# A change to a kernel

A Trainium2 kernel in Tile for eight cores. Each change is traced through the code before it is run; then its result is given, and at the end why.

## The inputs

From the reference program:

~~~python
D_MODEL = 1024
BATCH = 1
SEQ = 256
DEPTH = 2
GRID_W = 64
CTX_LEN = 256
HEAD_DIM = 64
N_HEADS_A = 8
N_KV_A = 2
N_HEADS_B = 8
N_KV_B = 2
BRANCH_WIDTH = 512
CONV_K = 3
WINDOW = 128
Q_BLOCK = 128
N_BRANCH = 3
N_EXPERTS = 16
EXPERT_HIDDEN = 1024
CAPACITY_FACTOR = 2
ROPE_BASE = 10000.0
EPS = 1e-6
NEG_INF = -1e30
KV_A = N_KV_A * HEAD_DIM
KV_B = N_KV_B * HEAD_DIM
KV_END = 2 * KV_A + 2 * KV_B
OFF_QA = KV_END
OFF_QB = OFF_QA + N_HEADS_A * HEAD_DIM
OFF_CONV = OFF_QB + N_HEADS_B * HEAD_DIM
OFF_GATE = OFF_CONV + 3 * BRANCH_WIDTH
PROJ_WIDTH = OFF_GATE + N_BRANCH * D_MODEL
kernel_name = "hybrid_parallel_gqa_window_shortconv_ecmoe_dit"
_drawn_inputs = setup_float32
def setup_float32(seed: int = 0) -> dict:
    key = jax.random.key(0)
    ks = jax.random.split(key, 22)
    D = D_MODEL
    def nrm(k, shape, scale):
        return jax.random.normal(k, shape, jnp.float32) * scale
    return {
        "x": nrm(ks[0], (BATCH, SEQ, D), 1.0),
        "c": nrm(ks[1], (BATCH, D), 1.0),
        "ctx": nrm(ks[2], (BATCH, CTX_LEN, D), 1.0),
        "c_ctx": nrm(ks[3], (D,), 1.0),
        "w_ada": nrm(ks[4], (DEPTH, D, 6 * D), 0.5 * D ** -0.5),
        "b_ada": nrm(ks[5], (DEPTH, 6 * D), 0.02),
        "g_mix": 1.0 + nrm(ks[6], (DEPTH, D), 0.02),
        "g_ffn": 1.0 + nrm(ks[7], (DEPTH, D), 0.02),
        "w_in": nrm(ks[8], (DEPTH, D, PROJ_WIDTH), D ** -0.5),
        "qg_a": 1.0 + nrm(ks[9], (DEPTH, HEAD_DIM), 0.02),
        "kg_a": 1.0 + nrm(ks[10], (DEPTH, HEAD_DIM), 0.02),
        "qg_b": 1.0 + nrm(ks[11], (DEPTH, HEAD_DIM), 0.02),
        "kg_b": 1.0 + nrm(ks[12], (DEPTH, HEAD_DIM), 0.02),
        "sink_b": nrm(ks[13], (DEPTH, N_HEADS_B), 0.5),
        "conv_w": nrm(ks[14], (DEPTH, CONV_K, BRANCH_WIDTH), CONV_K ** -0.5),
        "w_branch": nrm(ks[15], (DEPTH, N_BRANCH, BRANCH_WIDTH, D), BRANCH_WIDTH ** -0.5),
        "w_out": nrm(ks[16], (DEPTH, D, D), D ** -0.5),
        "w_router": nrm(ks[17], (DEPTH, D, N_EXPERTS), D ** -0.5),
        "w_e_gate": nrm(ks[18], (DEPTH, N_EXPERTS, D, EXPERT_HIDDEN), D ** -0.5),
        "w_e_up": nrm(ks[19], (DEPTH, N_EXPERTS, D, EXPERT_HIDDEN), D ** -0.5),
        "w_e_down": nrm(ks[20], (DEPTH, N_EXPERTS, EXPERT_HIDDEN, D), EXPERT_HIDDEN ** -0.5),
    }
def setup_float32(seed=0):
    import zlib
    import numpy as np
    out = dict(_drawn_inputs(seed))
    spreads = {}
    factors = {'ctx': 2.706,
     'g_mix': 4.532,
     'g_ffn': 6.314,
     'qg_a': 22.165,
     'kg_a': 23.655,
     'qg_b': 27.698,
     'kg_b': 31.77,
     'sink_b': 8.0}
    for name, (base, spread) in spreads.items():
        noise = np.random.default_rng([zlib.crc32(name.encode()), seed]).standard_normal(out[name].shape)
        drawn = base * np.exp(spread * noise) if base else spread * noise
        out[name] = __import__('jax').numpy.asarray(drawn.astype(out[name].dtype))
    for name, factor in factors.items():
        out[name] = (out[name] * factor).astype(out[name].dtype)
    return out
def setup_inputs():
    return {k: jnp.asarray(v).astype(jnp.bfloat16) for k, v in setup_float32(0).items()}
~~~

## The kernel

This version passes the check below. Parts that the changes do not touch are left out, as marked.

~~~python
import ml_dtypes
import numpy as np
import concourse.bass as bass
from concourse import mybir
BF = mybir.dt.bfloat16
F16 = mybir.dt.float16
F32 = mybir.dt.float32
ALU = mybir.AluOpType
ACT = mybir.ActivationFunctionType
AX = mybir.AxisListType
EIGHT = ("core_a", "core_b", "hbm")
EPS = 1e-6
# ... lines 13 to 18 left out
R1 = 22.0
# ... lines 20 to 37 left out
def _tables():
    t = {}
    eye = np.eye(128, dtype=np.float32)
    blk = np.zeros((128, 128), np.float32)
# ... lines 42 to 79 left out
def kernel(tc, ins, outs):
    nc = tc.nc
    V, S, G, PE, SY = nc.vector, nc.scalar, nc.gpsimd, nc.tensor, nc.sync
# ... lines 83 to 85 left out
    ET = mybir.EngineType
    with (
        tc.sbuf_pool(name="per", bufs=1) as per,
        tc.sbuf_pool(name="wx", bufs=NSLOT) as wxp,
# ... lines 90 to 96 stand in the diff
        def lbank(shape, dt=F32):
            return pp.tile(shape, dt, name="lo", tag="lo", bufs=2)
        def P(shape, dt, name):
# ... lines 100 to 102 left out
        hold = []
        bulk = []
        def release(us, after=None):
            if after is not None:
                hold.append(after)
            while bulk and us > 0:
                cost, fn = bulk.pop(0)
                fn()
                us -= cost
        def later(out, in_, cost):
            bulk.append((cost, lambda: wdma(out, in_, cost)))
        def wdma(out, in_, cost=0.79):
# ... lines 115 to 121 left out
            paced.append((i, cost))
            while hold:
                tc.add_manual_dep(i.ins, hold.pop().ins.name, DEP, reason="hold")
            return i
        cT = P([128, 2], BF, "cT")
        S.dma_start(out=cT[:, 0:1], in_=ins["c"].rearrange("a d -> d a"))
        SY.dma_start(out=cT[:, 1:2], in_=ins["c_ctx"][:].unsqueeze(1))
        identb = P([128, 128], BF, "identb")
        S.dma_start(out=identb[:], in_=T["idb"][:, :])
# ... lines 131 to 137 stand in the diff
        xin = wk.tile([128, 4, 128], BF, name="xin", tag="mg")
        SY.dma_start(out=xin[:, 0:2, :], in_=ins["x"][0].rearrange("(i p) d -> p i d", p=128))
        SY.dma_start(out=xin[:, 2:4, :], in_=ins["ctx"][0].rearrange("(i p) d -> p i d", p=128))
        SY.dma_start(out=wa[0][0][:, 0:2048], in_=ins["w_ada"][0][:, 0:2048])
        mask = P([128, 2, 256], BF, "mask")
        gml = P([128, 2, 2], BF, "gml")
        SY.dma_start(out=gml[:, :, 0], in_=ins["g_mix"].rearrange("l d -> d l"))
        bad = P([128, 12], BF, "bad")
        SY.dma_start(out=bad[:], in_=ins["b_ada"].rearrange("l (v s d) -> s d (l v)", v=6, s=8)[bass.ds(pid, 1)].squeeze(0))
        w_in = ins["w_in"]
        def alloc_mixer(l):
            w = {}
            w["q"] = wwp.tile([128, 8, 128], BF, name="wq")
            w["k"] = wwp.tile([128, 8, 64], BF, name="wkk")
            w["v"] = wwp.tile([128, 8, 64], BF, name="wv")
            w["cv"] = wwp.tile([128, 3, 8, 64], BF, name="wcv")
            w["g"] = wwp.tile([128, 3, 8, 128], BF, name="wg")
            w["b"] = wwp.tile([128, 2, 4, 128], BF, name="wb")
            w["c"] = wwp.tile([128, 8, 128], BF, name="wc")
            w["o"] = wwp.tile([128, 8, 128], BF, name="wo")
            return w
        def mixer_qkv(l, w, f):
            wl = w_in[l].rearrange("(k p) f -> p k f", p=128)
            kc = (pid // 4) * 256 + ((pid // 2) % 2) * 64
            f(w["q"][:], wl[:, :, bass.ds(512 + pid * 128, 128)], 1.46)
            f(w["k"][:], wl[:, :, bass.ds(kc, 64)], 0.73)
            f(w["v"][:], wl[:, :, bass.ds(kc + 128, 64)], 0.73)
        def mixer_rest(l, w):
            wl = w_in[l].rearrange("(k p) f -> p k f", p=128)
            for j in (1, 2, 0):
                later(w["cv"][:, j], wl[:, :, bass.ds(1536 + 512 * j + pid * 64, 64)], 0.73)
            for j in (2, 0, 1):
                later(w["g"][:, j], wl[:, :, bass.ds(3072 + 1024 * j + pid * 128, 128)], 1.46)
            wb = ins["w_branch"][l]
            for hf in range(2):
                later(w["c"][hf * 64:(hf + 1) * 64], wb[2].rearrange("(R p) f -> p R f", p=64)[:, :, bass.ds(pid * 128, 128)], 0.73)
            for j in range(2):
                later(w["b"][:, j], wb[j].rearrange("(R p) f -> p R f", p=128)[:, :, bass.ds(pid * 128, 128)], 0.73)
            later(w["o"][:], ins["w_out"][l].rearrange("(R p) f -> p R f", p=128)[:, :, bass.ds(pid * 128, 128)], 1.46)
# ... lines 177 to 179 left out
        ident16, blk, rot_f, cos_t, sin_t = t16[:, 0:128], t16[:, 128:256], t16[:, 256:384], t16[:, 384:640], t16[:, 640:896]
        pc = P([128, 387], F32, "pc")
        core, jcol, ident32 = pc[:, 0:2], pc[:, 2:3], pc[:, 259:387]
        own = [pc[0:32, 3:131], pc[0:16, 131:259]]
# ... lines 184 to 186 left out
        sel = [selt[:, 0:8], selt[0:16, 8:16]]
# ... lines 188 to 196 left out
        def late_loads():
            G.dma_start(out=mask[:], in_=T["maskb"][bass.ds(pidg // 4, 1)].squeeze(0).rearrange("p (a b) -> p a b", a=2))
            G.dma_start(out=sinkr[:], in_=ins["sink_b"].rearrange("l (g h) -> g l h", h=2)[bass.ds(pidg % 4, 1)].broadcast_to([128, 2, 2]))
            for hf in range(2):
                G.dma_start(out=cvw[hf * 64:(hf + 1) * 64], in_=ins["conv_w"].rearrange("l j d -> d l j"))
            G.dma_start(out=gml[:, :, 1], in_=ins["g_ffn"].rearrange("l d -> d l"))
            G.dma_start(out=wr[:], in_=ins["w_router"].rearrange("l d e -> d l e"))
# ... lines 204 to 209 stand in the diff
                    later(wa[l][i][:, o:o + 1024], ins["w_ada"][l][:, c0 + h * 1024:c0 + (h + 1) * 1024], 0.78)
        onesb = P([128, 1], BF, "onesb")
        G.memset(onesb[:], 1.0)
# ... lines 213 to 231 left out
        lall = [r8(lbuf, 100), r8(lbuf, 50)]
        x2all = [xbuf[:], r8(xbuf[:].rearrange("p R f -> p (R f)"), 256)]
        fall = mbuf[:, 0:4].rearrange("p R f -> p (R f)").bitcast(BF).rearrange("p (i R d) -> p i R d", i=2, R=8)
        shared = [mA, mB[0], mB[1], shr, shr2, ss8, xbuf, obuf, cbuf, mbuf]
        with tc.collective(replica_groups=[list(range(8))], shared_outs=[b[:] for b in shared], sems=NSEM) as cc:
            sems = iter(cc.sems)
            def xchg(dst, src, **kw):
                s = next(sems)
                cc.remote_dma_broadcast_einops(dst, src, remote_sem=s, **kw)
                cc.wait_inc(s, 16, acquire=[dst])
# ... lines 242 to 244 left out
            xres = P([128, 512], F32, "xres")
# ... lines 246 to 255 left out
            def send_ss2(a, b_, sq):
                n = b_ - a
                bs = bank([128, 512])
# ... lines 259 to 291 left out
            def mk_rstd(rstd, a, b_):
                br = bank([128, 512])
                PE.matmul(br[:, 0:b_ - a], ones8[:], ss8[:, a:b_], start=True, stop=True)
                S.activation(rstd[:, a:b_], br[:, 0:b_ - a], ACT.Ln, bias=eps[:])
                S.activation(rstd[:, a:b_], rstd[:, a:b_], ACT.Exp, scale=-0.5)
# ... lines 297 to 309 left out
            own16 = P([32, 2, 128], F16, "own16")
# ... lines 311 to 348 left out
            def ada_units(l):
                m0, n = ((16, 32), (0, 48))[l]
                pB = wk.tile([128, 48, 4], F32, name="pB", tag="rq", bufs=2)
                b = lbank([128, 48, 4])
                for m in range(n):
                    PE.matmul(b[:, m, :], wac(l, m0 + m), s4[:], start=True, stop=True)
                    if m == n - 1:
                        V.tensor_copy(pB[:, 0:n, :], b[:, 0:n, :])
                        xchg(mB[l][:], pB[:, 0:n].rearrange("p (v s) c -> p v s c", s=8), rearrange="R p v S c -> S p R v c")
                    if m % 8 == 7:
                        yield
            shp = P([128, 2, 3], F32, "shp")
            def ada_fold(l):
                if l == 0:
                    fold(mod[:, 2:6, :], mB[0], 4, 2)
                    V.tensor_copy(shp[:, :, 0], mod[:, 3, :])
                    xchg(shr[:, :, :, 0], shp[:, :, 0], repeat="R p c -> S p R c")
                else:
                    fold(mod[:, 6:12, :], mB[1], 6, 6)
                    V.tensor_copy(shp[:, :, 1], mod[:, 6, :])
                    V.tensor_copy(shp[:, :, 2], mod[:, 9, :])
                    xchg(shr2[:], shp[:, :, 1:3], repeat="R p c i -> S p R c i")
                    mkgain(g1, 1, 0)
                V.tensor_scalar(out=gt1h[:, l, :], in0=mod[:, l * 6 + 2, :], scalar1=0.5, scalar2=None, op0=ALU.mult)
                mkgain(g2, l, 1)
            def warm(n, after=None):
                b = lbank([128, 512])
                for _ in range(n):
                    i = PE.matmul(b[:], ident16, t16[:, 0:512], start=True, stop=True)
                    if after is not None:
                        tc.add_manual_dep(i.ins, after.ins.name, DEP, reason="warm")
                        after = None
            wex = {}
            order = [(nm, e, h) for e in range(2) for nm in ("w_e_gate", "w_e_up") for h in range(2)]
# ... lines 383 to 387 left out
                        wex[key] = wxp.tile([128, 4, 1024], BF, name="wx", tag="wx")
                    wdma(wex[key][:, f % 4, :], src[:, f, :])
                bulk.append((0.79, go))
            def load_experts(l, items):
                for nm, e, h in items:
                    for g in range(4):
                        load_chunk(l, nm, e, h * 4 + g)
            DOWN = [[(e, f) for f in range(8) for e in range(2)],
                    [(e, h * 4 + f) for f in range(4) for h in range(2) for e in range(2)]]
            def load_down(l, items):
                for e, f in items:
                    load_chunk(l, "w_e_down", e, f)
            load_experts(0, order)
            release(R0, xgi)
            def prologue(w):
                sh16 = wk.tile([128, 8, 2], F16, name="sh16", tag="sh16")
                V.tensor_copy(sh16[:], shr2[:, :, :, 0])
                bb = lbank([128, 16])
                for k in range(8):
                    PE.matmul(bb[:, 0:2], w["q"][:, k, :], sh16[:, k, :], start=(k == 0), stop=(k == 7))
                for k in range(8):
                    for h in range(2):
                        PE.matmul(bb[h * 64:(h + 1) * 64, 2:4], w["k"][:, k, :], sh16[:, k, :], start=(k == 0), stop=(k == 7))
                pb = wk.tile([128, 4], F32, name="pb", tag="pb")
# ... lines 412 to 424 stand in the diff
                parts = [(0, 256, 0), (256, 512, 1)] if l == 0 else [(0, 128, 0), (128, 256, 0)]
                xa = xbuf
# ... lines 427 to 436 stand in the diff
                        bb = lbank([128, 16])
                        for j in range(3):
                            for k in range(8):
                                PE.matmul(bb[0:64, j:1 + j], w["cv"][:, j, k, :], sh16[:, k, 0:1], start=(k == 0), stop=(k == 7))
                        V.tensor_copy(pbc[0:64, 0:3], bb[0:64, 0:3])
                    def gate_bias(j):
                        bb = lbank([128, 16])
                        for k in range(8):
                            PE.matmul(bb[:, 0:2], w["g"][:, j, k, :], sh16[:, k, :], start=(k == 0), stop=(k == 7))
                        V.tensor_scalar(out=pbg[:, 2 * j:2 * j + 2], in0=bb[:, 0:2], scalar1=0.5, scalar2=None, op0=ALU.mult)
# ... lines 447 to 452 stand in the diff
                    def __init__(u, qi, st):
                        u.qi, u.st, u.sl = qi, st, slice(st * 256, (st + 1) * 256)
                    def proj(u):
                        u.ps = bank([128, 512])
                        for k in range(8):
                            if u.qi == 0:
                                PE.matmul(u.ps[:, 0:256], w["q"][:, k, :], xa[:, k, u.sl], start=(k == 0), stop=(k == 7))
                            else:
                                for h in range(2):
# ... lines 462 to 468 stand in the diff
                        else:
                            S.activation(sq[:], u.ps[:, 0:256], ACT.Square, scale=1.0 / 16)
                        u.sq = sq
                    def blk(u):
                        u.p2 = bank([128, 512])
                        PE.matmul(u.p2[:, 0:256], blk, u.sq[:], start=True, stop=True)
                    def norm(u):
                        c = 2 * u.qi + u.st
                        rq = wk.tile([128, 256], F32, name="rq", tag="rq", bufs=2)
                        S.activation(rq[:], u.p2[:, 0:256], ACT.Ln, bias=eps[:])
                        S.activation(rq[:], rq[:], ACT.Exp, scale=-0.5)
                        o = qo if u.qi == 0 else ko
                        qn = wk.tile([128, 256], F16, name="qn", tag="qn", bufs=2)
                        if deferred:
                            V.scalar_tensor_tensor(out=qn[:], in0=u.t[:], scalar=pb[:, c:c + 1], in1=rq[:], op0=ALU.add, op1=ALU.mult)
                        else:
                            V.tensor_tensor(out=qn[:], in0=u.ps[:, 0:256], in1=rq[:], op=ALU.mult)
                        u.o, u.qn = o, qn
                    def fin(u):
                        o, qn = u.o, u.qn
                        if u.st == 0:
                            PE.matmul(u.p2[:, 256:512], rotg[:, u.qi, l, :], qn[:], start=True, stop=True)
                            a = wk.tile([128, 256], F16, name="ra", tag="ra", bufs=2)
                            V.tensor_tensor(out=a[:], in0=qn[:], in1=cosg[:, u.qi, l, :], op=ALU.mult)
                            b2 = wk.tile([128, 256], F16, name="rb", tag="rb", bufs=2)
                            V.tensor_tensor(out=b2[:], in0=u.p2[:, 256:512], in1=sin_t, op=ALU.mult)
                            V.tensor_tensor(out=o[:, u.sl], in0=a[:], in1=b2[:], op=ALU.add)
                        else:
                            V.tensor_scalar(out=o[:, u.sl], in0=qn[:], scalar1=gsel[:, u.qi, l:l + 1], scalar2=None, op0=ALU.mult)
                us = [QK(0, 0), QK(1, 0), QK(1, 1)] + ([QK(0, 1)] if ns == 2 else [])
                pv = bank([128, 4, 64])
                v = wk.tile([128, 4, 64], F16, name="v", tag="v")
                def vproj(tts):
# ... lines 502 to 513 stand in the diff
                    ps = lbank([128, 512])
                    for k in range(8):
                        for st in range(ns):
                            PE.matmul(ps[st * 64:(st + 1) * 64, 0:256], w["cv"][:, j, k, :], xa[:, k, st * 256:(st + 1) * 256], start=(k == 0), stop=(k == 7))
                    t = wk.tile([128, 256], F32, name="cvt%d" % j, tag="cvt%d" % j)
                    if deferred:
                        V.tensor_tensor(out=t[0:np_], in0=ps[0:np_, 0:256], in1=rstd[0:np_, 0:256], op=ALU.mult)
                        if j != 2:
                            V.tensor_scalar(out=t[0:np_], in0=t[0:np_], scalar1=pbc[0:np_, j:1 + j], scalar2=None, op0=ALU.add)
                    else:
                        V.tensor_copy(t[0:np_], ps[0:np_, 0:256])
                    cvt[j] = t
                us[0].proj()
# ... lines 527 to 555 stand in the diff
                G.memset(u[:, 257:258], 0.0)
# ... lines 557 to 568 stand in the diff
                    xchg(cbuf[:], pay[:], repeat="R p f -> S p R f")
                nq = 2 * ns
                at = [dict() for _ in range(nq)]
                osb = wk.tile([128, 512], F16, name="osb", tag="osb")
                def stA(qt):
                    d = at[qt]
                    k0 = 0 if qt < 2 else 2
                    nk = 4 - k0
                    d["k0"], d["nk"] = k0, nk
                    d["mx"] = wk.tile([128, 2], F32, name="mx", tag="mx", bufs=4)
# ... lines 579 to 587 left out
                def stB(qt):
                    d = at[qt]
                    nk = d["nk"]
# ... lines 591 to 596 left out
                    for h in range(2):
                        p = wk.tile([128, 512], F16, name="p", tag="p", bufs=3)
                        S.activation(p[:, 0:nk * 128], d["s"][h][:, 0:nk * 128], ACT.Exp, scale=0.125, bias=ng[:, h:h + 1], accum_out=z[:, h:h + 1])
                        d["p"].append(p)
# ... lines 601 to 603 left out
                def stC(qt):
                    d = at[qt]
                    nk = d["nk"]
                    pT = bank([128, 2, 4, 128], F16)
                    d["pt"] = wk.tile([128, 2, 4, 128], F16, name="ptS", tag="ptS", bufs=2)
                    for h in range(2):
# ... lines 610 to 617 stand in the diff
                    V.reciprocal(z[:], z[:])
                    pob = bank([128, 512])
                    po = pob[:, 0:128].rearrange("p (h d) -> p h d", h=2)
                    oT = pob[:, 128:192].bitcast(F16)
                    for h in range(2):
                        for k in range(d["nk"]):
# ... lines 624 to 629 stand in the diff
                    for a, b_, st in parts:
                        if b_ == e:
                            xchg(obuf[:, :, a:b_], osb[:, a:b_], repeat="R p f -> S p R f")
                            release(rel.pop(0), oi)
                gts = [None] * 3
                gps = {}
                def gate_units(j):
                    if deferred:
                        gate_bias(j)
                    ps = lbank([128, 512])
# ... lines 640 to 669 left out
                def fill(n):
                    for _ in range(n):
                        if next(filler, filler) is filler:
                            break
                def gate_act(j):
                    g = wk.tile([128, 512], F16, name="gt%d" % j, tag="gt%d" % j)
                    if deferred:
                        S.activation(g[:, 0:nt], gps[j][:, 0:nt], ACT.Tanh, scale=0.5, bias=pbg[:, 2 * j:2 * j + 1])
                    else:
                        S.activation(g[:, 0:nt], gps[j][:, 0:nt], ACT.Tanh, scale=0.5)
                    gts[j] = g
                stA(0)
# ... lines 682 to 724 stand in the diff
                mg = wk.tile([128, 512], F16, name="mg", tag="mg")
                for a, b_, st in parts:
                    n = b_ - a
                    pss = []
                    for j in range(2):
                        ps = bank([128, 512])
                        for R in range(4):
                            PE.matmul(ps[:, 0:n], w["b"][:, j, R, :], obuf[:, 4 * j + R, a:b_], start=(R == 0), stop=(R == 3))
                        pss.append(ps)
                    t0 = wk.tile([128, 256], F32, name="brt0", tag="brt0")
                    V.scalar_tensor_tensor(out=t0[:, 0:n], in0=gts[0][:, a:b_], scalar=1.0, in1=pss[0][:, 0:n], op0=ALU.add, op1=ALU.mult)
                    V.tensor_tensor(out=t2[:, a:b_], in0=t0[:, 0:n], in1=t2[:, a:b_], op=ALU.add)
                    t1 = wk.tile([128, 256], F32, name="brt1", tag="brt1")
                    V.scalar_tensor_tensor(out=t1[:, 0:n], in0=gts[1][:, a:b_], scalar=1.0, in1=pss[1][:, 0:n], op0=ALU.add, op1=ALU.mult)
# ... lines 739 to 746 stand in the diff
                bl = bank([128, 128])
                xg = wk.tile([128, 512], F16, name="xg2", tag="qk")
                sq = wk.tile([128, 512], BF, name="sq2", tag="cvt0")
                bT = bank([128, 4, 128], F16)
                x2p = wk.tile([128, 512], F16, name="x2p", tag="qq")
                lp = wk.tile([128, 100], F32, name="lp", tag="lp")
                sh2b = wk.tile([128, 2], F16, name="sh2b", tag="sh2b", bufs=1)
                V.tensor_copy(sh2b[:], mod[:, l * 6 + 3, :])
                for st in range(ns):
                    o0 = ntt * 17 + st * 16
                    PE.matmul(bl[:, o0:o0 + 16], sh2b[:, st:st + 1].broadcast_to([128, 128]), wr[:, l, :], start=True, stop=True)
                for a, b_, st in parts:
# ... lines 759 to 763 left out
                    S.activation(sq[:, a:b_], xres[:, a:b_], ACT.Square)
                    for tt in range(a // 128, b_ // 128):
                        ts = slice(tt * 128, (tt + 1) * 128)
                        PE.matmul(bl[:, tt * 16:(tt + 1) * 16], xg[:, ts], wr[:, l, :], start=True, stop=True)
                        PE.matmul(bl[:, ntt * 16 + tt:ntt * 16 + tt + 1], sq[:, ts], onesb[:], start=True, stop=True)
                V.tensor_copy(lp[:, 0:npay], bl[:, 0:npay])
                xchg(lall[l], lp[:, 0:npay], repeat="R p f -> S p R f")
                for tt in range(ntt):
                    PE.transpose(bT[:, tt, :], xg[:, tt * 128:(tt + 1) * 128], ident16)
                x2i = S.copy(x2p[:, 0:nt], bT[:, 0:ntt, :].rearrange("p a b -> p (a b)"))
# ... lines 774 to 784 stand in the diff
                af = wk.tile([128, 2, ns, 16], F32, name="af", tag="af")
                l_in = lg[:, 0:ntt * 16].rearrange("p (s i e) -> p i s e", s=ns, i=2)
                r_in = rst[:, 0:ntt].rearrange("p (s i) -> p i s", s=ns).unsqueeze(3).broadcast_to([128, 2, ns, 16])
                b_in = lg[:, ntt * 17:npay].rearrange("p (s e) -> p s e", s=ns).unsqueeze(1).broadcast_to([128, 2, ns, 16])
                V.tensor_tensor(out=af[:], in0=l_in, in1=r_in, op=ALU.mult)
                V.tensor_tensor(out=af[:], in0=af[:], in1=b_in, op=ALU.add)
                am = wk.tile([128, 2, ns], F32, name="am", tag="am")
                V.tensor_reduce(out=am[:], in_=af[:], axis=AX.X, op=ALU.max)
                V.tensor_tensor(out=af[:], in0=af[:], in1=am[:].unsqueeze(3).broadcast_to([128, 2, ns, 16]), op=ALU.subtract)
# ... lines 794 to 798 left out
                nr = 16 * ns
# ... lines 800 to 802 left out
                aT = wk.tile([128, 256], F32, name="aT", tag="u")
# ... lines 804 to 817 left out
                pm = wk.tile([32, 256], F16, name="pm", tag="pm")
# ... lines 819 to 830 left out
                for hb in range(2):
                    bg = bank([128, 4, rows])
                    for bi in range(4):
                        for st in range(ns):
                            for i in range(2):
                                tt = st * 2 + i
                                PE.matmul(bg[:, bi, st * 64:(st + 1) * 64], x2all[l][:, hb * 4 + bi, tt * 128:(tt + 1) * 128], sg[:, i, st * 64:(st + 1) * 64],
                                          start=(i == 0), stop=(i == 1))
                    s2 = (shr[:, hb * 4:(hb + 1) * 4, 0:ns, 0] if l == 0 else shr2[:, hb * 4:(hb + 1) * 4, 0:ns, 1]).unsqueeze(3).broadcast_to([128, 4, ns, 64])
                    V.tensor_tensor(out=xs[:, hb * 4:(hb + 1) * 4, 0:rows].rearrange("p b (s j) -> p b s j", s=ns),
                                    in0=bg[:].rearrange("p b (s j) -> p b s j", s=ns), in1=s2, op=ALU.add)
                nj = 32 * ns
                aus = []
                def half(t, hf):
                    if ns == 2:
                        return t[:, hf * 4:hf * 4 + 4, :]
# ... lines 847 to 852 stand in the diff
                        for k in range(8):
                            PE.matmul(o.rearrange("p (s j) -> p s j", s=ns), wex[nm, l, e, k // 4][:, k % 4, f * 128:(f + 1) * 128], rhs(k), start=(k == 0), stop=(k == 7))
                    pg = bank([128, 8, nj])
                    for f in range(8):
                        mm(pg[:, f, :], "w_e_gate", f)
                    th = wk.tile([128, 8, nj], F16, name="th", tag="ptS", bufs=2)
                    S.activation(th[:], pg[:], ACT.Tanh, scale=0.5)
                    h1 = wk.tile([128, 8, nj], F32, name="h1", tag="f32a", bufs=2)
# ... lines 861 to 870 stand in the diff
                            fs = range(hf * 4, hf * 4 + 4) if ns == 2 else (hf * 2, hf * 2 + 1, hf * 2 + 4, hf * 2 + 5)
                            for n_, f in enumerate(fs):
# ... lines 873 to 908 stand in the diff
                    for e in range(2):
                        for st in range(2):
                            r0 = st * 64 + e * 32
                            if ns == 2:
                                ff, lo, last = f, st * 32, f == 7
                            else:
                                ff, lo, last = st * 4 + f, 0, f == 3
# ... lines 916 to 918 left out
                V.tensor_scalar(out=y[:, 512:1024], in0=pd[1][:], scalar1=gate[:], scalar2=None, op0=ALU.mult)
                yi = S.activation(y[:, 0:512], pd[0][:], ACT.Copy, scale=gate[:])
# ... lines 921 to 929 stand in the diff
                    a0 = a - st * 256
                    ps = bank([128, 512])
                    hs = slice(st * 64, (st + 1) * 64) if ns == 2 else slice(0, 128)
# ... lines 933 to 938 stand in the diff
                        sq = wk.tile([128, 256], BF, name="sq", tag="sq1", bufs=2)
# ... lines 940 to 958 stand in the diff
        for i in range(2):
            SY.dma_start(out=outs[0][0, i * 128:(i + 1) * 128, :], in_=fall[:, i].rearrange("p R d -> p (R d)"))
~~~

## The check

Each version is built for the chip and then run in the instruction-level simulator with its race detector on. The run must end, and the outputs must be finite and agree with the reference within bounds. A version can fail by a data race, a semaphore race, a deadlock, NaN or inf, wrong values, a read of memory that it has not written, or a refusal by the build. The simulator fills memory that was never written with NaN and refuses most reads of bytes that still belong to an earlier tile. Tile gives a tile its slot at its first write; tiles of one tag take their slots in the order in which the code first writes them, while other ready work may be reordered; a deadlock over slots is found when the kernel is built. The race detector takes semaphore waits and drains, with what follows from them, as order. Queue order serves between TensorE's matmuls and transposes, except in the row-tile case below; on another engine it does not order a compute instruction's write after an earlier compute instruction's read, whatever the distance. It also counts as data races, when nothing orders them, two engines on one PSUM bank and 32-partition quadrant, reads included; two matmuls from different row tiles of one tiling mode into one bank and quadrant; and two Pool instructions in which different Q7 cores both read or both write the same 16 partitions, the cores being counted from each operand's start partition. A wait on an engine's compute instruction covers its earlier compute instructions. Most reads of SBUF or PSUM bytes last written under another tensor's name are refused, padding included.

## Change 1, to the kernel above

~~~diff
--- before.py
+++ after.py
@@ -90,7 +90,7 @@
         tc.sbuf_pool(name="ww", bufs=1) as wwp,
         tc.sbuf_pool(name="wk", bufs=1) as wk,
         tc.psum_pool(name="ps", bufs=1) as pp,
-        tc.manual_schedule(engines={ET.Activation, ET.SP, ET.PE}),
+        tc.manual_schedule(engines={ET.Activation, ET.SP, ET.PE, ET.DVE}),
     ):
         def bank(shape, dt=F32):
             return pp.tile(shape, dt, name="bk", tag="bk", bufs=6)
@@ -131,7 +131,7 @@
         identb = identb[:]
         S.preload_act_table_set("exp_and_others")
         wa = []
-        for l in range(2):
+        for l in range(1):
             wa.append([wxp.tile([128, 4096], BF, name="wa", tag="wx"), wxp.tile([128, 4096], BF, name="wa", tag="wx")])
         def wac(l, m):
             return wa[l][m // 32][:, (m % 32) * 128:(m % 32 + 1) * 128]
@@ -204,6 +204,8 @@
             G.dma_start(out=selt[:], in_=T["sel"][:, :, :])
         gain_loads()
         def load_ada(l):
+            if l == 1:
+                wa.append([wxp.tile([128, 4096], BF, name="wa", tag="wx"), wxp.tile([128, 4096], BF, name="wa", tag="wx")])
             for i, c0 in ((0, 0), (0, 2048), (1, 4096))[1 - l:]:
                 for h in range(2):
                     o = c0 % 4096 + h * 1024
@@ -412,13 +414,7 @@
                 pbs = wk.tile([128, 4], F32, name="pbs", tag="pbs")
                 V.tensor_copy(pb[:], bb[:, 0:4])
                 V.tensor_scalar(out=pbs[:], in0=pb[:, 0:4], scalar1=1.0 / 16, scalar2=None, op0=ALU.mult)
-                bvp = lbank([128, 2, 64])
-                for st in range(2):
-                    for k in range(8):
-                        PE.matmul(bvp[:, st, :], sh16[:, k, st:st + 1].broadcast_to([128, 128]), w["v"][:, k, :], start=(k == 0), stop=(k == 7))
-                bv = wk.tile([128, 2, 64], F32, name="bv", tag="bv")
-                V.tensor_copy(bv[:], bvp[:])
-                return sh16, pb, pbs, bv
+                return sh16, pb, pbs
             def layer(l, w, pro=None):
                 ns = 2 if l == 0 else 1
                 nt = 256 * ns
@@ -427,10 +423,10 @@
                 deferred = l == 1
                 rel = list(RELEASE[l])
                 if deferred:
-                    sh16, pb, pbs, bv = pro
+                    sh16, pb, pbs = pro
                     rstd = wk.tile([128, 512], F32, name="rstd", tag="rstd")
                     rtok = wk.tile([128, 4], F32, name="rtok", tag="rtok")
-                    rj = wk.tile([128, 128], F32, name="rj", tag="cpay")
+                    rj = wk.tile([128, 128], F32, name="rj", tag="rb", bufs=2)
                     pbc = wk.tile([128, 4], F32, name="pbc", tag="pbc")
                     pbg = wk.tile([128, 6], F32, name="pbg", tag="pbg")
                     def conv_bias():
@@ -447,6 +443,7 @@
                     def mk_rtok(tt):
                         V.scalar_tensor_tensor(out=rj[:], in0=rstd[:, tt * 128:(tt + 1) * 128], scalar=1.0, in1=ident32, op0=ALU.mult, op1=ALU.mult, accum_out=rtok[:, tt:tt + 1])
                     mk_rstd(rstd, 0, 256)
+                    mk_rstd(rstd, 256, 512)
                 qo = wk.tile([128, 512], F16, name="qq", tag="qq")
                 ko = wk.tile([128, 512], F16, name="qk", tag="qk")
                 class QK:
@@ -462,7 +459,7 @@
                                     u.last = PE.matmul(u.ps[h * 64:(h + 1) * 64, 0:256], w["k"][:, k, :], xa[:, k, u.sl], start=(k == 0), stop=(k == 7))
                         sq = wk.tile([128, 256], F16, name="qksq", tag="qksq", bufs=3)
                         if deferred:
-                            u.t = wk.tile([128, 256], F32, name="qkt", tag="qkt", bufs=2)
+                            u.t = wk.tile([128, 256], F32, name="qkt", tag="f32a" if u.qi and u.st else "qkt", bufs=2)
                             V.tensor_tensor(out=u.t[:], in0=u.ps[:, 0:256], in1=rstd[:, u.sl], op=ALU.mult)
                             c = 2 * u.qi + u.st
                             S.activation(sq[:], u.t[:], ACT.Square, scale=1.0 / 16, bias=pbs[:, c:c + 1])
@@ -502,12 +499,18 @@
                     for tt in tts:
                         for k in range(8):
                             PE.matmul(pv[:, tt, :], xa[:, k, tt * 128:(tt + 1) * 128], w["v"][:, k, :], start=(k == 0), stop=(k == 7))
-                    if deferred:
-                        for tt in tts:
-                            mk_rtok(tt)
-                            V.scalar_tensor_tensor(out=v[:, tt, :], in0=pv[:, tt, :], scalar=rtok[:, tt:tt + 1], in1=bv[:, tt // 2, :], op0=ALU.mult, op1=ALU.add)
-                    else:
+                    if not deferred:
                         V.tensor_copy(v[:, tts[0]:tts[-1] + 1, :], pv[:, tts[0]:tts[-1] + 1, :])
+                def vbias():
+                    bvp = lbank([128, 2, 64])
+                    for st in range(2):
+                        for k in range(8):
+                            PE.matmul(bvp[:, st, :], sh16[:, k, st:st + 1].broadcast_to([128, 128]), w["v"][:, k, :], start=(k == 0), stop=(k == 7))
+                    bv = wk.tile([128, 2, 64], F32, name="bv", tag="bv")
+                    V.tensor_copy(bv[:], bvp[:])
+                    for tt in range(4):
+                        mk_rtok(tt)
+                        V.scalar_tensor_tensor(out=v[:, tt, :], in0=pv[:, tt, :], scalar=rtok[:, tt:tt + 1], in1=bv[:, tt // 2, :], op0=ALU.mult, op1=ALU.add)
                 np_ = 64 * ns
                 cvt = {}
                 def conv_proj(j):
@@ -527,29 +530,30 @@
                 us[1].proj()
                 us[0].blk()
                 us[0].norm()
-                if deferred:
-                    mk_rstd(rstd, 256, 512)
                 us[2].proj()
                 us[1].blk()
                 us[1].norm()
                 if ns == 2:
                     us[3].proj()
                 us[0].fin()
-                us[1].fin()
-                us[2].blk()
-                us[2].norm()
-                vproj((0, 1))
-                if ns == 2:
+                if deferred:
+                    vproj((0, 1))
+                    us[2].blk()
+                    us[2].norm()
+                    us[1].fin()
+                    vproj((2, 3))
+                else:
+                    us[1].fin()
+                    us[2].blk()
+                    us[2].norm()
+                    vproj((0, 1))
                     us[3].blk()
                     us[3].norm()
-                vproj((2, 3))
+                    vproj((2, 3))
                 S.preload_act_table_set("exp_and_others")
-                if deferred:
-                    conv_bias()
                 us[2].fin()
                 if ns == 2:
                     us[3].fin()
-                conv_proj(1)
                 u = wk.tile([128, 258], F32, name="u", tag="u")
                 pay = wk.tile([128, 256], F16, name="cpay", tag="cpay", bufs=1)
                 G.memset(u[:, 0:1], 0.0)
@@ -557,12 +561,13 @@
                 if ns == 1:
                     G.memset(pay[64:128, :], 0.0)
                 cv = wk.tile([128, 256], F32, name="cv", tag="cv", bufs=1)
-                def conv_rest():
+                def conv_rest1():
                     if deferred:
                         V.scalar_tensor_tensor(out=u[0:np_, 1:257], in0=cvt[2][0:np_], scalar=pbc[0:np_, 2:3], in1=cvt[1][0:np_], op0=ALU.add, op1=ALU.mult)
                     else:
                         G.tensor_tensor(out=u[0:np_, 1:257], in0=cvt[2][0:np_], in1=cvt[1][0:np_], op=ALU.mult)
                     G.tensor_scalar(out=cv[0:np_], in0=u[0:np_, 0:256], scalar1=cvf[0:np_, l, 0:1], scalar2=None, op0=ALU.mult)
+                def conv_rest2():
                     V.scalar_tensor_tensor(out=cv[0:np_], in0=u[0:np_, 1:257], scalar=cvf[0:np_, l, 1:2], in1=cv[0:np_], op0=ALU.mult, op1=ALU.add)
                     V.scalar_tensor_tensor(out=cv[0:np_], in0=u[0:np_, 2:258], scalar=cvf[0:np_, l, 2:3], in1=cv[0:np_], op0=ALU.mult, op1=ALU.add)
                     G.tensor_tensor(out=pay[0:np_], in0=cvt[0][0:np_], in1=cv[0:np_], op=ALU.mult)
@@ -610,8 +615,8 @@
                         for k in range(nk):
                             PE.transpose(pT[:, h, k, :], d["p"][h][:, k * 128:(k + 1) * 128], ident16)
                     for h in range(2):
-                        (S.copy if (h == 0 or qt >= 2) else V.tensor_copy)(d["pt"][:, h, 0:nk, :], pT[:, h, 0:nk, :])
-                def stD(qt):
+                        (S.copy if ((h == 0 and (ns == 2 or qt == 1)) or qt >= 2) else V.tensor_copy)(d["pt"][:, h, 0:nk, :], pT[:, h, 0:nk, :])
+                def stD1(qt):
                     d = at[qt]
                     z = d["z"]
                     V.tensor_tensor(out=z[:], in0=z[:], in1=d["es"][:], op=ALU.add)
@@ -624,6 +629,9 @@
                             PE.matmul(po[:, h, :], d["pt"][:, h, k, :], v[:, d["k0"] + k, :], start=(k == 0), stop=(k == d["nk"] - 1))
                     ot = wk.tile([128, 2, 64], F16, name="ot", tag="ot", bufs=2)
                     V.tensor_tensor(out=ot[:], in0=po, in1=z[:].unsqueeze(2).broadcast_to([128, 2, 64]), op=ALU.mult)
+                    d["ot"], d["oT"] = ot, oT
+                def stD2(qt):
+                    ot, oT = at[qt]["ot"], at[qt]["oT"]
                     PE.transpose(oT, ot[:].rearrange("p h d -> p (h d)"), ident16)
                     oi = V.tensor_copy(osb[:, qt * 128:(qt + 1) * 128], oT)
                     e = (qt + 1) * 128
@@ -682,43 +690,61 @@
                 stB(0)
                 stA(1)
                 stB(1)
-                conv_proj(2)
-                conv_proj(0)
-                fill(8)
-                conv_rest()
-                stC(0)
-                gate_act(2)
                 if nq > 2:
+                    conv_proj(1)
+                    conv_proj(2)
+                    conv_rest1()
+                    conv_proj(0)
+                    fill(8)
+                    stC(0)
+                    gate_act(2)
                     fill(2)
                     stA(2)
+                    conv_rest2()
                     fill(2)
                     stB(2)
-                    stD(0)
-                    fill(4)
+                    stD1(0)
+                    fill(2)
                     stC(1)
+                    stD2(0)
+                    fill(2)
                     stA(3)
+                    gate_act(0)
+                    stB(3)
+                    stD1(1)
+                    fill(3)
+                    stC(2)
+                    stD2(1)
+                    fill(5)
+                    gate_act(1)
+                    stD1(2)
+                    fill(3)
+                    stC(3)
+                    stD2(2)
+                    fill(2)
+                    stD1(3)
+                    fill(2)
+                    stD2(3)
+                else:
+                    vbias()
+                    conv_bias()
+                    conv_proj(1)
+                    stC(0)
+                    conv_proj(2)
+                    conv_rest1()
+                    stD1(0)
+                    stC(1)
+                    conv_proj(0)
+                    stD2(0)
+                    fill(8)
+                    conv_rest2()
+                    stD1(1)
+                    gate_act(2)
+                    fill(5)
+                    stD2(1)
                     fill(3)
                     gate_act(0)
-                    stB(3)
-                    stD(1)
-                    fill(3)
-                    stC(2)
-                    fill(3)
-                    gate_act(1)
-                    stD(2)
-                    fill(3)
-                    stC(3)
-                    fill(3)
-                    stD(3)
-                else:
-                    fill(4)
-                    stD(0)
-                    fill(2)
-                    stC(1)
-                    fill(4)
-                    gate_act(0)
-                    stD(1)
-                    fill(6)
+                    fill(8)
                     gate_act(1)
                 fill(99)
                 S.preload_act_table_set(LNEXP)
@@ -739,8 +765,8 @@
                     mgi = V.tensor_tensor(out=mg[:, a:b_], in0=t1[:, 0:n], in1=t2[:, a:b_], op=ALU.add)
                     xchg(mbuf[:, :, a:b_], mg[:, a:b_], repeat="R p f -> S p R f")
                     release(rel.pop(0), mgi)
-                if l == 0:
-                    ada_fold(0)
+                    if l == 0 and st == 0:
+                        ada_fold(0)
                 warm(2)
                 ntt = 2 * ns
                 npay = ntt * 17 + ns * 16
@@ -774,11 +800,12 @@
                 xchg(x2all[l], x2p[:, 0:nt], repeat="R p f -> S p R f")
                 hold.append(x2i)
                 if l == 0:
-                    load_ada(1)
-                    load_down(0, DOWN[0][:8])
+                    load_down(0, DOWN[0])
                 release(1e9)
                 lg = wk.tile([128, 100], F32, name="lg", tag="lg")
-                V.tensor_reduce(out=lg[:, 0:npay], in_=lall[l].rearrange("p R f -> p f R"), axis=AX.X, op=ALU.add)
+                lsrc = lall[l].rearrange("p R f -> p f R")
+                V.tensor_reduce(out=lg[:, ntt * 16:npay], in_=lsrc[:, ntt * 16:npay], axis=AX.X, op=ALU.add)
+                V.tensor_reduce(out=lg[:, 0:ntt * 16], in_=lsrc[:, 0:ntt * 16], axis=AX.X, op=ALU.add)
                 rst = wk.tile([128, 4], F32, name="rst", tag="rst")
                 S.activation(rst[:, 0:ntt], lg[:, ntt * 16:ntt * 17], ACT.Ln, scale=1.0 / 1024, bias=eps[:])
                 S.activation(rst[:, 0:ntt], rst[:, 0:ntt], ACT.Exp, scale=-0.5)
@@ -847,6 +874,24 @@
                     return t.rearrange("p (s f) j -> p s f j", s=2)[:, :, hf * 2:hf * 2 + 2, :]
                 def whole(t):
                     return t if ns == 2 else t.rearrange("p (s f) j -> p s f j", s=2)
+                sgt = []
+                gate = wk.tile([128, 1], F32, name="gate", tag="gate")
+                def own_gate():
+                    bga = bank([128, 256])
+                    PE.matmul(bga[:], own[l], aT[0:nr], start=True, stop=True)
+                    bow = lbank([128, 256])
+                    PE.matmul(bow[:], own16[0:nr, l, :], pm[0:nr], start=True, stop=True)
+                    oh = wk.tile([128, 256], F16, name="oh", tag="ra", bufs=2)
+                    V.tensor_scalar(out=oh[:], in0=bow[:], scalar1=jcol, scalar2=None, op0=ALU.is_equal)
+                    gj = wk.tile([128, 256], F32, name="gj", tag="cv")
+                    V.scalar_tensor_tensor(out=gj[:], in0=oh[:], scalar=0.5, in1=bga[:], op0=ALU.mult, op1=ALU.mult, accum_out=gate[:])
+                def scatter(c2):
+                    bs = lbank([128, 2, 256])
+                    for c in range(2):
+                        PE.matmul(bs[:, c, :], sel[l][:, c2 * 2 + c, :], pm[0:nr], start=True, stop=True)
+                    sgc = wk.tile([128, 2, 256], F16, name="sgt", tag=("brt0", "brt1", "mg", "osb")[c2])
+                    V.tensor_scalar(out=sgc[:], in0=bs[:], scalar1=jcol, scalar2=None, op0=ALU.is_equal)
+                    sgt.append(sgc)
                 for e in range(2):
                     rhs = lambda k: xs[:, k, 0:rows].rearrange("p (s e j) -> p s e j", s=ns, e=2)[:, :, e, :]
                     def mm(o, nm, f):
@@ -861,10 +906,16 @@
                     V.scalar_tensor_tensor(out=h1[:], in0=th[:], scalar=1.0, in1=pg[:], op0=ALU.add, op1=ALU.mult)
                     au = wk.tile([128, 8, nj], BF, name="au", tag="gt%d" % e)
                     if e == 0:
+                        own_gate()
+                        scatter(0)
                         pu = bank([128, 8, nj])
                         for f in range(8):
                             mm(pu[:, f, :], "w_e_up", f)
+                            if f == 3:
+                                scatter(1)
                         V.tensor_tensor(out=au[:], in0=h1[:], in1=pu[:], op=ALU.mult)
+                        scatter(2)
+                        scatter(3)
                     else:
                         for hf in range(2):
                             pu = bank([128, 4, nj])
@@ -873,36 +924,6 @@
                                 mm(pu[:, n_, :], "w_e_up", f)
                             V.tensor_tensor(out=half(au[:], hf), in0=half(h1[:], hf), in1=whole(pu[:]), op=ALU.mult)
                     aus.append(au)
-                    if e == 0 and l == 0:
-                        for _ in ada_units(1):
-                            pass
-                        load_down(0, DOWN[0][8:])
-                        release(1e9)
-                        nw = alloc_mixer(1)
-                        mixer_qkv(1, nw, wdma)
-                        mixer_rest(1, nw)
-                        release(2.1)
-                if l == 0:
-                    ada_fold(1)
-                bga = bank([128, 256])
-                PE.matmul(bga[:], own[l], aT[0:nr], start=True, stop=True)
-                bow = lbank([128, 256])
-                PE.matmul(bow[:], own16[0:nr, l, :], pm[0:nr], start=True, stop=True)
-                oh = wk.tile([128, 256], F16, name="oh", tag="ra", bufs=2)
-                V.tensor_scalar(out=oh[:], in0=bow[:], scalar1=jcol, scalar2=None, op0=ALU.is_equal)
-                gj = wk.tile([128, 256], F32, name="gj", tag="cv")
-                gate = wk.tile([128, 1], F32, name="gate", tag="gate")
-                V.scalar_tensor_tensor(out=gj[:], in0=oh[:], scalar=0.5, in1=bga[:], op0=ALU.mult, op1=ALU.mult, accum_out=gate[:])
-                sgt = []
-                def scatter(c2):
-                    bs = lbank([128, 2, 256])
-                    for c in range(2):
-                        PE.matmul(bs[:, c, :], sel[l][:, c2 * 2 + c, :], pm[0:nr], start=True, stop=True)
-                    sgc = wk.tile([128, 2, 256], F16, name="sgt", tag=("brt0", "brt1", "mg", "osb")[c2])
-                    V.tensor_scalar(out=sgc[:], in0=bs[:], scalar1=jcol, scalar2=None, op0=ALU.is_equal)
-                    sgt.append(sgc)
-                for c2 in range(4):
-                    scatter(c2)
                 y = wk.tile([128, 1024], F16, name="y", tag="f32a", bufs=2)
                 pd = [bank([128, 512]) for _ in range(2)]
                 for f in range(8 // (3 - ns)):
@@ -921,9 +942,15 @@
                 S.preload_act_table_set(LNEXP)
                 xchg(ybuf[:], y[:], rearrange="R p (S f) -> S p R f")
                 if l == 0:
-                    release(3.0, yi)
-                    npro = prologue(nw)
-                warm(2)
+                    hold.append(yi)
+                    load_ada(1)
+                    nw = alloc_mixer(1)
+                    mixer_rest(1, nw)
+                    release(4.7)
+                    mixer_qkv(1, nw, wdma)
+                    release(2.1)
+                    for _ in ada_units(1):
+                        pass
                 pcs = []
                 for a, b_, st in parts:
                     n = b_ - a
@@ -933,6 +960,9 @@
                     for c in range(8):
                         PE.matmul(ps[:, 0:n], ybuf[hs, c, :], sgt[c // 2][hs, c % 2, a0:a0 + n], start=(c == 0), stop=(c == 7))
                     pcs.append(ps)
+                if l == 0:
+                    warm(4)
+                    ada_fold(1)
                 for ci, (a, b_, st) in enumerate(parts):
                     V.scalar_tensor_tensor(out=xres[:, a:b_], in0=pcs[ci][:, 0:b_ - a], scalar=mod[:, l * 6 + 5, st:st + 1], in1=xres[:, a:b_], op0=ALU.mult, op1=ALU.add)
                     if l == 0:
@@ -940,19 +970,19 @@
                         S.activation(sq[:], xres[:, a:b_], ACT.Square)
                         send_x(1, a, b_)
                         si_ = send_ss2(a, b_, sq)
-                        if ci == 1:
-                            load_experts(1, order)
-                            load_down(1, DOWN[1])
-                            release(R1, si_)
-                    else:
-                        bf_ = bank([128, 128])
-                        PE.transpose(bf_[:], xres[:, a:b_], ident32)
-                        fp = wk.tile([128, 128], BF, name="fp", tag="fp", bufs=2)
-                        V.tensor_copy(fp[:], bf_[:])
-                        xchg(fall[:, ci], fp[:], repeat="R p d -> S p R d")
                 if l == 0:
-                    warm(3)
+                    load_experts(1, order)
+                    load_down(1, DOWN[1])
+                    release(R1, si_)
+                    npro = prologue(nw)
+                    warm(4)
                     return nw, npro
+                for ci, (a, b_, st) in enumerate(parts):
+                    bf_ = bank([128, 128])
+                    PE.transpose(bf_[:], xres[:, a:b_], ident32)
+                    fp = wk.tile([128, 128], BF, name="fp", tag="fp", bufs=2)
+                    (V.tensor_copy if ci == 0 else S.copy)(fp[:], bf_[:])
+                    xchg(fall[:, ci], fp[:], repeat="R p d -> S p R d")
             warm(6, g1i)
             nw, npro = layer(0, W)
             layer(1, nw, pro=npro)
~~~

### Trace

1. The hunks in order:
   - DVE joins `manual_schedule`.
   - `wa[1]` (two `wx` tiles) is now made inside `load_ada(1)`.
   - `prologue` loses `bv`, which moves to `vbias` (one `lo` bank).
   - `rj` takes tag `rb`. The second `mk_rstd` moves to the layer's start.
   - `u.t` of `QK(1,1)` takes `f32a`.
   - `vproj`, `fin` and the conv steps are reordered. `conv_rest` and `stD` are split, and the copy engine in `stC` changes.
   - `ada_fold(0)` goes inside the `parts` loop.
   - All of `DOWN[0]` is loaded at once. The `lg` reduce is split in two.
   - `own_gate` and `scatter` move into expert 0.
   - `load_ada(1)`, the mixer loads, `ada_units(1)`, `ada_fold(1)` and `prologue` move later. The last transposes get their own loop.

2. Are the new `wa[1]` bytes loaded before `ada_units(1)` reads them? `later` only queues. `release(1e9)` in the same layer emptied `bulk`, so `load_ada(1)` puts six items of 0.78 first. `release(4.7)`: after five, 0.80 remains; after six, 0.02 remains, still above 0, so all six are issued plus one `cv` load. Columns are `wa[1][0]` 0 to 4095 and `wa[1][1]` 0 to 2047. `wac(1, 0..47)` reads exactly these: m=31 ends at 4095 of tile 0, m=47 ends at 2047 of tile 1. Closed by that count.

3. Mixer weights of layer 1. `mixer_qkv(1, nw, wdma)` issues q, k, v at once, before `prologue(nw)` and `vbias`. `release(2.1)` issues two `cv` pieces (2.1, 1.37, 0.64) and one `g`. The rest costs 1.46·2 + 0.73·4 + 1.46 = 7.3, inside `release(R1, si_)` with R1 = 22. Every mixer weight is written before layer 1 starts. The experts' remainder is flushed by `release(1e9)` in layer 1.

4. The `wx` order is now `wa0` (2), gate/up (8), down (4), `wa1` (2), then layer 1. Can a down load wait for ever? It waits on an older slot, whose readers are the `wac` matmuls or expert matmuls. The latter stand later in program order, but on the printed lines they need only gate/up weights, which come first. The value of `NSLOT` and the body of `wdma` are left out; no printed line makes a cycle.

5. The `p` tag has three buffers, and `stB(0)`, `stB(1)` write four. The fourth Exp waits on ScalarE for `stC(0)`'s transposes. With VectorE now in order, can VectorE be stuck behind that Exp? Layer 1 runs `vbias`, `conv_bias`, `conv_proj(1)`, `stC(0)`, taking `lo` banks three times with two slots. The third needs `V.tensor_copy(bv[:], bvp[:])`, whose inputs are PE results; the following VectorE steps use `rstd`, `pv` and `bb`, none from the fourth Exp. So VectorE drains, PE reaches `stC(0)`, the slot frees. Layer 0: `conv_proj` evacuations are plain copies from PSUM. Lines 601 to 603 are left out; the reader of `z` that shows is in `stD1`, after `stC`.

6. Later trips in layer 0. `stB(2)`'s sixth `p` needs a slot freed by `stC(1)`. Between them stand `stD1(0)` and `fill(2)`; `stD1(0)` uses `pt` copied before `stB(2)` on ScalarE, and `z` of tile 0. `stB(3)`'s eighth needs `stC(2)`; between stand `stD1(1)` and `fill(3)`, with `pt` of tile 1 likewise copied earlier. No cycle.

7. Banks `bk`, six slots. In layer 1 `pv` now lives until `vbias`. At `vproj((0, 1))` the live ones are at most `us[2].ps`, `p2` of units 0, 1 and 2, and `pv`. After the last `fin`, `pv` remains, and if `stA` takes one bank per head, two tiles add four: five. `pT` comes after `vbias` has read `pv`. `pob` lives from `stD1` to `stD2` beside one `pT` and at most two score banks. Fits.

8. Does `pv` keep its four column groups? Each group's `start=True` clears bits over the whole bank, as the Trainium skill's PSUM page says, not data; groups run one after another, so each finished sum stays. In `pob` the transpose into `oT` follows `ot`, which VectorE makes from `po`, so the bank is not used by both at once.

9. `v` in layer 1: `vproj` writes nothing, and `vbias` writes tt = 0..3 from `pv` before `stD1(0)` reads `v`. `rtok[:, tt]` comes from `rstd`, whose both halves are written at the start. `rj` is third to write in `rb` after the two `b2` tiles of units 0 and 1; `us[0].fin`'s add freed the slot. `u.t` of unit (1,1) is 1024 bytes in an `f32a` slot that already holds `y` of 2048.

10. Conv chain. Layer 1: `conv_bias` writes `pbc` before `conv_proj(1)`. `conv_rest1` needs `cvt[2]`, `cvt[1]`, both projected; `conv_rest2` needs `cvt[0]`, projected before it. Layer 0 has the same order.

11. Fill counts. The old layer 1 reached `gate_act(2)` at 8 and `gate_act(1)` at 8+4+2+4+6 = 24. The new one does so at 8, 16, 24, as does layer 0 (8; 2+2+2+2; 3+5). Eight units per gate fit both ends; the filler's lines are left out. No gate act precedes the count that equal gates give.

12. `own_gate` and `scatter` read `aT`, `pm`, `own16` and `sel`, written before the expert loop. Their tags `brt0`, `brt1`, `mg`, `osb`, `cv` had last readers earlier in the layer. `scatter(1)` writes an `lo` bank, not `pu`, so the sums in `pu` are untouched. VectorE evacuates in order `oh`, `gj`, `sgt`, so two `lo` slots suffice.

13. Remote reuse. `x2all[1]` lies on `xbuf`: a peer writes it only after getting this core's `mg`, which follows all projections, gates included. `send_x(1)` follows all `y`, hence all gathers. `fall` lies on `mbuf` and likewise follows `y`. `ada_fold(0)` runs once (`st == 0`), so the exchange count is unchanged. `ada_fold(1)` still precedes `send_x(1)` and `prologue`, which read its results.

14. Engine legality: `S.copy` reads PSUM and writes SBUF bf16; the Trainium skill's PSUM page allows ScalarE PSUM reads of any dtype. The `lg` reduces cover 0:64 and 64:100 for layer 0, 0:32 and 32:50 for layer 1, together all of `npay`.

15. Weighing: no printed line gives a race, a stale read or a cycle. The riskiest new order is VectorE in program order against the three-slot `p` tag; it is closed because the VectorE steps before `stC(0)` take nothing from the waiting Exp. The left-out filler and `stB` tail are the remaining doubt. The forecast is a pass.

Verdict before the run: it passes the check (chance of passing: 77 in 100).

### Result

The version passed the check.

## Why change 1 passed

A near version deadlocked:

~~~text
concourse.bass_interp.DeadlockException: Deadlock detected!
Tile rj_1620 (needed by I-1822, InstTensorScalarPtr from kernel.py::444) is waiting for a slot of tag 'cpay' of pool 'wk' (bufs=1); all of that tag's slots are held by cpay_1758.
Tile lo_1880 (needed by I-1881, InstMatmult from kernel.py::520) is waiting for a slot of tag 'lo' (without tag= or offset=, a tile's tag is its name) of pool 'ps' (bufs=2); all of that tag's slots are held by lo_1830, lo_1856.
If the tiles on a line above must be live at the same time, raise bufs= for their tag or give some of them another tag.
[cut]
~~~

From that version to this one:

~~~diff
--- before.py
+++ after.py
@@ -427,5 +427,5 @@
                     rstd = wk.tile([128, 512], F32, name="rstd", tag="rstd")
                     rtok = wk.tile([128, 4], F32, name="rtok", tag="rtok")
-                    rj = wk.tile([128, 128], F32, name="rj", tag="cpay")
+                    rj = wk.tile([128, 128], F32, name="rj", tag="rb", bufs=2)
                     pbc = wk.tile([128, 4], F32, name="pbc", tag="pbc")
                     pbg = wk.tile([128, 6], F32, name="pbg", tag="pbg")
~~~

The case is decided by slot order. Settled build rule: a tile takes its slot at its first write, and a slot is free only after its holder's last use. In layer 1 `G.memset(pay[64:128, :], 0.0)` first writes `pay` (tag `cpay`, one slot) before the attention steps. `pay` is finished in `conv_rest2` and then read by `xchg(cbuf[:], pay[:], ...)`.

`vbias()` calls `mk_rtok`, which first writes `rj`, ahead of both. With `ET.DVE` in `manual_schedule`, VectorE keeps code order, so `conv_rest2` cannot pass it. In the near version `rj` had tag `cpay`, so it waited for `pay`, and `pay` waited behind it. The message names `rj_1620` and `cpay_1758`. Its second line likely is `conv_proj(2)`, waiting for `lo` slots whose VectorE readers (of `conv_bias` and `conv_proj(1)`) stand behind `rj`.

Here `rj` has `tag="rb", bufs=2`. In layer 1 only `us[0].fin` and `us[1].fin` write `b2` first, and each is read by the VectorE add that follows it, before `vbias`. Both tiles are 512 bytes per partition (256 F16, 128 F32).

The kernel before the change had `cpay` too, but `vproj` wrote `rj` before the memset of `pay`, so `pay` waited for `rj` and no cycle arose.

On a chip. No chip run of this version is shown, and a pass in the simulator leaves that open.

The trace in hindsight. Step 9 decided it: `rj` is third in `rb` and `us[0].fin`'s add frees the slot. It did not ask why `cpay` had to be left, and step 15 named the `p` tag as riskiest; step 5 listed VectorE inputs without the slot wait of `rj`.

Step 3, "Every mixer weight is written before layer 1 starts": the lines show the loads issued before then, not landed.

Step 6, "`pt` copied before `stB(2)` on ScalarE": in layer 0 the `h == 1` half of tiles 0 and 1 is `V.tensor_copy`; only their `h == 0` half is ScalarE. The conclusion stands.

The counts (six loads, 7.3, 8/16/24, 64:100, 32:50) recount correctly. Steps 4, 5, 7 and 11 rested partly on left-out lines (`NSLOT`, `stB`, `stA`, filler); the pass settles those doubts for the simulator.

To carry over. When a change moves a tile's first write later on an engine kept in code order, list the other tiles of its tag: with one slot, a holder first written earlier and finished only behind that write on the same engine is a deadlock.
